# A change to a kernel

A Trainium2 kernel in raw Bass. Each change is traced through the code before it is run; then its result is given, and at the end why.

## The inputs

From the reference program:

~~~python
D_MODEL = 1024
BATCH = 1
SEQ = 256
DEPTH = 2
CHUNK = 64
HG_HEADS = 4
HG_DK = 128
HG_W = HG_HEADS * HG_DK
RET_HEADS = 4
RET_DK = 128
RET_DV = 256
RET_QK = RET_HEADS * RET_DK
RET_V = RET_HEADS * RET_DV
ML_HEADS = 4
ML_DK = 128
ML_DV = 256
ML_QK = ML_HEADS * ML_DK
ML_V = ML_HEADS * ML_DV
CONV_W = 4
D_FF = 4 * D_MODEL
EPS = 1e-6
GATE_CAP = 15.0
ROPE_BASE = 10000.0
N_EVEN = (DEPTH + 1) // 2
N_ODD = DEPTH // 2
EVEN_IN = 4 * HG_W + 2 * RET_QK + 2 * RET_V
EVEN_OUT = HG_W + RET_V
ODD_IN = 2 * ML_QK + 2 * ML_V + 2 * ML_HEADS
DEPTH_2 = 1
N_HEADS = 8
HEAD_DIM = 128
ATTN_WIDTH = N_HEADS * HEAD_DIM
CONV_WIDTH = 1024
CONV_K = 3
MOBA_BLOCK = 256
MOBA_TOPK = 3
Q_CHUNK = 8
N_BUCKETS = 32
MAX_DISTANCE = 128
IN_WIDTHS = (ATTN_WIDTH, ATTN_WIDTH, ATTN_WIDTH, ATTN_WIDTH,
             CONV_WIDTH, CONV_WIDTH, CONV_WIDTH, CONV_WIDTH,
             D_MODEL, D_MODEL)
IN_COLS = sum(IN_WIDTHS)
IN_OFFSETS = tuple(int(o) for o in np.cumsum(IN_WIDTHS)[:-1])
def setup_inputs(seed=0):
    out = dict(first_inputs(seed))
    for name, value in second_inputs(seed + 1).items():
        if name != "x":
            out[name + "_2"] = value
    return out
def setup_inputs(seed=0):
    import zlib
    import numpy as np
    out = dict(_drawn_inputs(seed))
    spreads = {}
    factors = {'hg_lower_bound': 2.934,
     'od_conv_b': 7.458,
     'norm_g_2': 8.0,
     'rel_bias_2': 64.0,
     'w_o_attn_2': 3.774}
    for name, (base, spread) in spreads.items():
        noise = np.random.default_rng([zlib.crc32(name.encode()), seed]).standard_normal(out[name].shape)
        drawn = base * np.exp(spread * noise) if base else spread * noise
        out[name] = __import__('jax').numpy.asarray(drawn.astype(out[name].dtype))
    for name, factor in factors.items():
        out[name] = (out[name] * factor).astype(out[name].dtype)
    return out
~~~

## The kernel

This version passes the check below. Parts that the changes do not touch are left out, as marked.

~~~python
from contextlib import ExitStack
import numpy as np
import concourse.bass as bass
from concourse import mybir
F32 = mybir.dt.float32
F32R = mybir.dt.float32r
U8 = mybir.dt.uint8
ALU = mybir.AluOpType
ACT = mybir.ActivationFunctionType
AX_X = mybir.AxisListType.X
P = 128
D = 1024
SEQ = 256
KT = D // P
TT = SEQ // P
# ... lines 16 to 44 left out
ROWS1 = 121
# ... lines 46 to 50 left out
    half = P // 2
# ... lines 52 to 205 left out
def build(nc, a, out):
    ctx = ExitStack()
    with ctx:
# ... lines 209 to 237 left out
        ident = place("ident", (P, P), F32)
        col1 = place("col1", (P, ROWS1), F32)
# ... lines 240 to 264 left out
        PS = [ctx.enter_context(nc.psum_tensor(f"bank{i}", [P, 512], F32)) for i in range(8)]
        scratch_dram = nc.dram_tensor("bias_scratch", (ATT_HEADS, 384), F32, kind="Internal").ap()
        gate_dram = nc.dram_tensor("gate_scratch", (1, D), F32, kind="Internal").ap()
        names = (
            "raw0 raw1 raw2 raw3 raw_q0 raw_q1 raw_q2 raw_h0 hi hi_first hi_piece hi_half lo_piece lo_dve used evac_act evac_dve "
            "up_half up_low up_sum x_row x_hsq x_hb d_x0 d_x1 d_ident d_rows d_small d_tables d_causal d_wg d_u d_bias d_out d_grow d_gate piece fin_c "
            "const d_masks masks cols colsT step_dve lo_ada mod x_ssq x_sd x_rs den_fold den_sum x_own x_w x_n x_t ada_sum h_back hh hl hpart h_scaled x_rs0 x_bc0 wk hturn "
# ... lines 272 to 278 left out
        S = {n: ctx.enter_context(nc.semaphore("s_" + n)) for n in names}
        raw_sem = [S["raw0"], S["raw1"], S["raw2"], S["raw3"]]
        block = ctx.enter_context(nc.Block())
        wf = work[:, :, :].rearrange("p k t -> p (k t)")
# ... lines 283 to 290 left out
        rows1, rows2 = ar[:, 10240:10368], ar[:, 10368:10496]
# ... lines 292 to 315 left out
        gT, MT = wf[0:HEADS, 0:SEQ], wf[0:HEADS, SEQ:2 * SEQ]
# ... lines 317 to 326 left out
        work_t = wf.rearrange("p (t d) -> p t d", t=TT)
        hh, hl = hx[:, :, 0, :], hx[:, :, 1, :]
# ... lines 329 to 375 left out
        def den_total(g):
            return wf[:, 512 + 512 * g:1024 + 512 * g]
# ... lines 378 to 383 left out
        def half_of(half):
            return slice(512 * half, 512 * (half + 1))
# ... lines 386 to 411 left out
        def wait_evac(eng, u, t=None):
# ... lines 413 to 433 left out
            if u in OWN and t is not raw:
                if u == OWN[0]:
                    return hx_flat[:, 0:UELEMS] if t is wh else hx_flat[:, UELEMS:2 * UELEMS]
                return (wh_end if t is wh else wl_end)[:, :]
            return t[:, u % RING, :]
        def slot(t, u):
            return part(t, u).rearrange("p (k c) -> p k c", k=SLABS[UNITS[u][0]])
        def wait_home(eng, u):
            if u in OWN:
                wait_used(eng, last_of("ma"))
                eng.wait_ge(S["lg"], ATT_HEADS)
                eng.wait_ge(S["p"], ATT_HEADS)
                eng.wait_ge(S["pt"], ATT_HEADS)
            elif u >= RING:
                wait_used(eng, u - RING)
        def pieces_landed(u):
            return (S["raw_q0"], S["raw_q1"], S["raw_q2"], raw_sem[0]) if u == 0 else (S["raw_h0"], raw_sem[1])
        def piece_of(u, n):
            w = KT // len(pieces_landed(u))
            return slice(w * n, w * n + w)
        def bank(u):
            return PS[BANK_OF[u]]
        def wide_bank(u, g):
            return PS[PAIR_OF[u][g]]
        def wide_home(u, g):
            role, i = UNITS[u][4:]
            if role in ("aq", "ak", "ag"):
                return {"aq": a_q, "ak": a_k, "ag": a_g}[role][:, 2 * i + g, :]
            return (c_u if role == "cc" else c_t)[:, g * SEQ:(g + 1) * SEQ]
        def wait_wide(eng, b):
            wait_evac(eng, max(u for u in WIDE_OF if b in PAIR_OF[u]))
        def up_block(u, g):
            layer, i = UPS.index(UNITS[u][4]), UNITS[u][5]
            n = 2 * (i - 2) + g
            return 28 * layer + n, PS[(0, 1, 3, 2)[n % 4]]
        def up_home(i):
            return wf[:, 512 * (i % RING):512 * (i % RING + 1)]
        def up_before(u):
            v = next((w for w in range(u - 1, -1, -1) if UNITS[w][0] != "C"), None)
# ... lines 473 to 480 stand in the diff
                    eng.dma_start(rel_in, a["rel_bias"]).then_inc(S["d_small"], 16)
                    eng.dma_start(onehot, a["tbl"][0:32, T_ONEHOT:T_ONEHOT + SEQ]).then_inc(S["d_small"], 16)
                if u == 6:
                    eng.dma_start(mask_rows, a["tbl"][:, T_MASKS:T_END]).then_inc(S["d_masks"], 16)
                if u == RING:
                    eng.dma_start(tables[:, :], a["tbl"][:, 0:T_CAUSAL]).then_inc(S["d_tables"], 16)
                if u == 8:
                    eng.dma_start(wg[:, :, :],
                                  a["od_w_in"][:, 3072:3080].rearrange("(k p) c -> p k c", p=P)).then_inc(S["d_wg"], 16)
                    eng.dma_start(gzb[:, :], a["gate_b"].broadcast_to([P, 8])).then_inc(S["d_wg"], 16)
                if u == at("mv"):
                    eng.wait_ge(S["y_ret"], 2)
                    eng.dma_start(tables[:, 0:384], a["tbl"][:, T_CAUSAL:T_CAUSAL + 384]).then_inc(S["d_causal"], 16)
                for n, (v, i) in enumerate((("up0", 3), ("up0", 8), ("up1", 3), ("up1", 8))):
                    if u == at(v, i):
                        if n % 2 == 0:
                            eng.wait_ge(S["yl_turn"], turn_count(n, len(TURNS[n]) - 1))
                        else:
                            eng.wait_ge(S["x_n"], 4 * n)
                        src = a["rows1"]
                        eng.dma_start(grow, bass.AP(tensor=src.tensor, offset=src.offset + P * (16 * n + 8),
                                                    ap=[[0, P], [1, D]])).then_inc(S["d_grow"], 16)
                if u == at("aq", 1):
                    eng.wait_ge(S["mod"], 12)
                    eng.dma_start(gate_dram.rearrange("o (k p) -> p (o k)", p=P), mod[:, 16:24],
                                  allow_slow_non_contiguous=True).then_inc(S["d_gate"], 16)
                if u == at("out5"):
                    eng.wait_ge(S["aout"], ATT_HEADS)
                    eng.wait_ge(S["d_gate"], 16)
                    eng.dma_start(fin_gate, gate_dram.broadcast_to([P, D])).then_inc(S["d_gain"], 16)
                    eng.dma_start(fin_gain, a["final_gain"].broadcast_to([P, D])).then_inc(S["d_gain"], 16)
                if u == at("av"):
                    eng.wait_ge(S["warg"], HEADS)
                    eng.wait_ge(S["gbm"], 1)
                    eng.wait_ge(S["d_u"], 16)
                    src = scratch_dram
                    eng.dma_start(bias[:, :, :], bass.AP(tensor=src.tensor, offset=src.offset,
                                                         ap=[[1, P], [384, ATT_HEADS], [1, SEQ]])).then_inc(S["d_bias"], 16)
                if u >= RING:
                    wait_low(eng, u - RING)
                if u < 2:
# ... lines 522 to 527 stand in the diff
                for half, done in enumerate((S["fin_act"], S["fin_dve"])):
                    if (t, half) != (1, 0):
                        eng.wait_ge(done, t + 1)
                        eng.dma_start(out[t * P:(t + 1) * P, half_of(half)], fin_t[:, t, half_of(half)]).then_inc(S["d_out"], 16)
            eng.wait_ge(S["d_out"], 64)
        @block.tensor
        def _(eng):
            def mm(o, l, r, start, stop):
                return eng.matmul(o, l, r, start=start, stop=stop, skip_group_check=True)
            def a_first(u):
                def both(w, h, k, first=False, last=False):
                    for g in range(2):
# ... lines 540 to 545 stand in the diff
                        eng.wait_ge(S["hi_piece"], n)
                    else:
                        eng.wait_ge(S["hi"], SPLIT_OF[u] + 1)
                    for k in range(2 * n, 2 * n + 2):
                        eng.wait_ge(S["hh"], k + 1)
                        both(slot(wh, u), hh, k, first=k == 0)
                    if n < 3:
                        eng.wait_ge(S["lo_piece"], n + 1)
                    else:
                        wait_low(eng, u)
                    for k in range(2 * n, 2 * n + 2):
                        both(slot(wl, u), hh, k)
                    for k in range(2 * n, 2 * n + 2):
                        eng.wait_ge(S["hl"], k + 1)
                        m = both(slot(wh, u), hl, k, last=k == KT - 1)
                m.then_inc(S["used"], 1)
            def t_first(u, n):
                if n not in LATE:
                    x_turn(n, 0)
                for t in range(TT):
                    dst = PS[t][:, :]
                    wait_bank(eng, u, t)
                    for k in range(KT):
                        v = u + k // 4
                        if t == 0 and k % 4 == 0:
                            eng.wait_ge(S["hi"], SPLIT_OF[v] + 1)
                            wait_low(eng, v)
                        eng.wait_ge(S["hh"], h_count(n, t, k))
                        mm(dst, hh[:, k, tokens(t)], slot(wh, v)[:, k % 4, :], k == 0, False)
                        mm(dst, hh[:, k, tokens(t)], slot(wl, v)[:, k % 4, :], False, False)
                    for k in range(KT):
                        if (t, k) == (0, 4):
                            x_turn(n, 1)
                        v = u + k // 4
                        eng.wait_ge(S["hl"], h_count(n, t, k))
                        m = mm(dst, hl[:, k, tokens(t)], slot(wh, v)[:, k % 4, :], False, k == KT - 1)
                        if (t, k) == (1, 3):
                            m.then_inc(S["used"], 1)
                    m.then_inc(S["t0"] if t == 0 else S["used"], 1)
            def hidden_turn(layer):
                eng.wait_ge(S["sq"], 16 * layer + 2)
                for i in range(2):
                    for g in range(2):
                        for t in range(TT):
                            c = 512 * t + P * (2 * i + g)
                            m = eng.transpose(hidden_turned(i)[:, g * SEQ + t * P:g * SEQ + (t + 1) * P], wf[:, c:c + P], ident[:, :])
# ... lines 592 to 630 left out
            def f_low_last(u):
                w_hi, w_lo, o = slot(wh, u), slot(wl, u), bank(u)
                wait_bank(eng, u, BANK_OF[u])
                for n in range(2):
# ... lines 635 to 638 left out
                    for g in range(2):
                        for k in range(4 * n, 4 * n + 4):
                            c, dst = slice(g * P, (g + 1) * P), o[:, g * SEQ:(g + 1) * SEQ]
                            mm(dst, w_hi[:, k, c], hh[:, k, :], (g, k) == (0, 0), False)
                            mm(dst, w_hi[:, k, c], hl[:, k, :], False, False)
# ... lines 644 to 650 left out
            def f_forward(u):
                w_hi, w_lo, o = slot(wh, u), slot(wl, u), bank(u)
                wait_bank(eng, u, BANK_OF[u])
                for g in range(2):
                    for k in range(KT):
                        c, dst = slice(g * P, (g + 1) * P), o[:, g * SEQ:(g + 1) * SEQ]
                        mm(dst, w_hi[:, k, c], hh[:, k, :], k == 0, False)
                        mm(dst, w_hi[:, k, c], hl[:, k, :], False, False)
# ... lines 659 to 663 left out
            def t_forward(u):
                k0 = 4 * (UNITS[u][5] % 2)
                w_hi, w_lo = slot(wh, u), slot(wl, u)
                for t in range(TT):
# ... lines 668 to 670 left out
                    h_hi, h_lo = hh[:, :, c], hl[:, :, c]
# ... lines 672 to 684 left out
            def b_part(u, t, half, first, last):
# ... lines 686 to 688 left out
                for k in range(2):
                    y_hi, y_lo = yh[:, kt + k, t * P:(t + 1) * P], yl[:, kt + k, t * P:(t + 1) * P]
                    mm(acc(t, half)[:, :], y_hi, w_hi[:, k, half_of(half)], first and k == 0, False)
                    mm(acc(t, half)[:, :], y_hi, w_lo[:, k, half_of(half)], False, False)
                    m = mm(acc(t, half)[:, :], y_lo, w_hi[:, k, half_of(half)], False, last and k == 1)
# ... lines 694 to 715 left out
            def merged_turn(t):
                for half in range(2):
                    eng.wait_ge(S["merged"], 2 * t + half + 1)
                    for j in range(4):
                        m = eng.transpose(m_bank(t, half)[:, j * P:(j + 1) * P],
                                          merged[:, t, 512 * half + j * P:512 * half + (j + 1) * P], ident[:, :])
                    m.then_inc(S["mturn"], 1)
            def b_last():
                first = at("out6")
                for t in range(TT):
                    eng.wait_ge(S["yl6"], 2 * t + 2)
                    for half in range(2):
                        if (t, half) == (1, 1):
                            continue
                        for u in range(first, NU):
                            if (t, half) == (0, 0):
                                eng.wait_ge(S["hi"], SPLIT_OF[u] + 1)
                                wait_low(eng, u)
                            m = b_part(u, t, half, u == first, u == NU - 1)
                        m.then_inc(S["acc"], 1)
                        if (t, half) == (0, 0):
                            merged_turn(1)
                for piece in range(2):
                    for u in range(first, NU):
                        m = b_piece(u, piece, u == first, u == NU - 1)
                        if piece == 1:
                            m.then_inc(S["used"], 1)
                    if piece == 0:
                        m.then_inc(S["piece"], 1)
            def b_piece(u, piece, first, last):
                i, dst = UNITS[u][5], end_piece(piece)
                for k in range(2):
                    w_hi, w_lo = slot(wh, u)[:, k, end_columns(piece)], slot(wl, u)[:, k, end_columns(piece)]
                    y_hi, y_lo = yh[:, 2 * i + k, P:2 * P], yl[:, 2 * i + k, P:2 * P]
                    mm(dst, y_hi, w_hi, first and k == 0, False)
                    mm(dst, y_hi, w_lo, False, False)
                    m = mm(dst, y_lo, w_hi, False, last and k == 1)
                return m
            def x_turn(n, t):
                for k in range(KT):
                    if k % 4 == 0:
                        if n in LATE:
                            eng.wait_ge(S["x_n"], x_count(n, t, k // 4))
                        else:
                            eng.wait_ge(S["x_w"], 2 * t + k // 4 + 1)
                    src = x if n in LATE else work_t
# ... lines 762 to 777 stand in the diff
                    m = mm(PS[7][:, tokens(t)], rs[:, t:t + 1].broadcast_to([P, P]), ident[:, :], True, True)
                m.then_inc(S["x_bc0"], 1)
            def idle_products(n):
                for _ in range(n):
                    mm(PS[1][:, 0:SEQ], ones[:, 0:1].broadcast_to([P, P]), ones[:, 0:1].broadcast_to([P, SEQ]), True, True)
# ... lines 783 to 789 stand in the diff
                eng.transpose(PS[3][:, SEQ:SEQ + ROWS2], rows2[0:ROWS2, :], ident[0:ROWS2, 0:ROWS2])
                mm(PS[3][0:ATT_HEADS, 0:SEQ], rel_in, onehot, True, True).then_inc(S["colsT"], 1)
            def level_scores(i):
                half, lv = items[i]
                dst = PS[2 + i % 2]
                if i >= 2:
                    eng.wait_ge(S["pred"], i - 1)
                eng.wait_ge(S["z"], lv + 1)
                z = z_at(lv)
                if lv == 7:
                    for h in range(2):
                        q, k = g_qk[:, 2 * half + h, 0, :], g_qk[:, 2 * half + h, 1, :]
                        mm(dst[:, 2 * h * P:(2 * h + 1) * P], k[:, 0:P], q[:, 0:P], True, True)
                        m = mm(dst[:, (2 * h + 1) * P:(2 * h + 2) * P], z[:, 2 * half + h, 0:P], q[:, P:2 * P], True, True)
                else:
                    for h in range(HEADS):
                        m = mm(dst[:, h * P:(h + 1) * P], z[:, h, 0:P], z[:, h, P:2 * P], True, True)
                m.then_inc(S["smm"], 1)
            def gated_out():
                eng.wait_ge(S["pred"], len(items))
                for t in range(TT):
                    for h in range(HEADS):
                        dst, d = PS[2 + t][:, h * DK:(h + 1) * DK], slice(h * DK, (h + 1) * DK)
                        if t == 0:
                            m = mm(dst, wf[:, (2 * h) * P:(2 * h + 1) * P], g_v[:, 0, d], True, True)
                        else:
                            mm(dst, wf[:, 1024 + h * P:1024 + (h + 1) * P], g_v[:, 0, d], True, False)
                            m = mm(dst, wf[:, (2 * h + 1) * P:(2 * h + 2) * P], g_v[:, 1, d], False, True)
                    m.then_inc(S["hout"], 1)
            def ret_scores():
                eng.wait_ge(S["rope"], 4)
                for h in range(HEADS):
                    rq, rk = r_qk[:, h, 0, :], r_qk[:, h, 1, :]
                    mm(PS[4 + h][:, 0:SEQ], rk[:, 0:P], rq, True, True)
                    m = mm(PS[4 + h][:, SEQ:SEQ + P], rk[:, P:2 * P], rq[:, P:2 * P], True, True)
                m.then_inc(S["rmm"], 1)
            def values_out(dst, t, v, h, probs):
                d = slice(h * RET_DV, (h + 1) * RET_DV)
                if t == 0:
                    return mm(dst, probs[:, 0:P], v[:, 0, d], True, True)
                mm(dst, probs[:, P:2 * P], v[:, 0, d], True, False)
                return mm(dst, probs[:, 2 * P:3 * P], v[:, 1, d], False, True)
            def turn(p, j):
# ... lines 833 to 836 left out
                for n, b in enumerate(blocks):
                    for t in range(TT):
                        c = b - 8 if hg else b
                        m = eng.transpose(bank_j[:, n * SEQ + t * P:n * SEQ + (t + 1) * P],
                                          src[:, t, c * P:(c + 1) * P], ident[:, :])
# ... lines 842 to 857 left out
            def gate_rows():
                eng.wait_ge(S["g"], 1)
                for tt in range(TT):
                    m = eng.transpose(PS[7][0:HEADS, tt * P:(tt + 1) * P], gg[:, tt, :], ident[:, :])
                m.then_inc(S["gT"], 1)
            def gate_max(j):
                if j == 0:
                    eng.wait_ge(S["M"], 2)
                for h in (2 * j, 2 * j + 1):
                    mm(PS[5 + j][:, (h % 2) * SEQ:(h % 2 + 1) * SEQ],
                       ident[:, h:h + 1].broadcast_to([P, P]), wf[:, SEQ:2 * SEQ], True, True)
                if j == 1:
                    for tt in range(TT):
                        m = eng.transpose(PS[7][:, 256 + 4 * tt:260 + 4 * tt], MT[:, tt * P:(tt + 1) * P],
                                          ident[0:HEADS, 0:HEADS])
# ... lines 873 to 898 left out
            def att_turn(h):
# ... lines 900 to 904 left out
                pr = wf[:, 384 * (h % 2):384 * (h % 2 + 1)]
                for j in range(3):
                    m = eng.transpose(PS[4][:, j * P:(j + 1) * P], pr[:, j * P:(j + 1) * P], ident[:, :])
                m.then_inc(S["tr"], 1)
            def att_out(h):
# ... lines 910 to 912 left out
                pt, o = wf[:, 768 + 384 * (h % 2):768 + 384 * (h % 2 + 1)], PS[6]
# ... lines 914 to 1006 left out
        def _(eng):
            steps = [0]
            def link(ins):
                steps[0] += 1
                ins.then_inc(S["step_dve"], 1)
                eng.wait_ge(S["step_dve"], steps[0])
# ... lines 1013 to 1041 left out
            def x_root(n, t):
                eng.wait_ge(S["x_sd"], 2 * n + t + 1)
                return eng.reciprocal(rs[:, t:t + 1], sd[:, t:t + 1])
# ... lines 1045 to 1056 left out
            def prenorm_first():
                eng.wait_ge(S["colsT"], 1)
                tensor(col1[:, :], PS[2][:, 0:ROWS1]).then_inc(S["cols"], 1)
                eng.wait_ge(S["cols"], 1)
                for n in range(4):
                    split_piece(n)
                    eng.wait_ge(S["hh"], 2 * n + 2)
                    for k in (2 * n, 2 * n + 1):
                        stt(hl[:, k, :], x_bank(k), gain(0, k), hh[:, k, :].bitcast(F32), ALU.mult,
                            ALU.subtract).then_inc(S["hl"], 1)
                x_root(0, 0).then_inc(S["x_rs0"], 1)
# ... lines 1068 to 1072 left out
            def first_root_row():
                x_root(0, 1).then_inc(S["x_rs0"], 1)
                eng.wait_ge(S["x_bc0"], 1)
                link(tensor(x_row0, PS[7][:, 0:SEQ]))
            def root_back():
                link(tt(back_pick, ident[:, :], x_row0[:, SEQ - 1:P - 1:-1], ALU.mult))
                link(eng.tensor_reduce(rs[:, 24:25], back_pick, AX_X, ALU.add))
            def y_gain(p, t, half):
                eng.wait_ge(S["ysq"], 4 * p + 2 * t + half + 1)
                return tt(yg[:, t, half_of(half)], acc(t, half)[:, :], grow[:, half_of(half)], ALU.mult)
            def x_new(p, t, last_gain):
# ... lines 1084 to 1086 left out
                for half in range(2):
                    stt(x[:, t, half_of(half)], yg[:, t, half_of(half)], rs[:, 2 + t:3 + t], x[:, t, half_of(half)],
                        ALU.mult, ALU.add).then_inc(S["x_n"], 1)
            def x_scaled(n, t):
                link(x_root(n, t))
                for half in range(2):
                    ts(work_t[:, t, half_of(half)], x[:, t, half_of(half)], rs[:, t:t + 1], None, ALU.mult).then_inc(S["x_w"], 1)
            def h_low(n, t, part):
                eng.wait_ge(S["hh"], h_count(n, t, 4 * part + 3))
                if n in LATE:
                    for k in range(4 * part, 4 * part + 4):
                        stt(hl[:, k, tokens(t)], x_half(t, k), gain(n, k), hh[:, k, tokens(t)].bitcast(F32), ALU.mult,
                            ALU.subtract).then_inc(S["hl"], 1)
                else:
                    c = slice(4 * part, 4 * part + 4)
                    for k in range(4 * part, 4 * part + 4):
                        m = ts(h_shift[:, k, tokens(t)], x_half(t, k), gain(n, k), mod[:, k:k + 1], ALU.mult, ALU.add)
                    link(m)
                    tt(hl[:, c, tokens(t)], h_shift[:, c, tokens(t)], hh[:, c, tokens(t)].bitcast(F32),
                       ALU.subtract).then_inc(S["hl"], 4)
            def hand_over(n, u):
                p = n - 1
                eng.wait_ge(S["d_grow"], 16 * n)
                y_gain(p, 0, 0)
                x_new(p, 0, y_gain(p, 0, 1))
                if n not in LATE:
                    x_scaled(n, 0)
                y_gain(p, 1, 0)
                if n in LATE:
                    h_low(n, 0, 0)
                    x_new(p, 1, y_gain(p, 1, 1))
                    h_low(n, 0, 1)
                    x_root(n, 0).then_inc(S["x_rs"], 1)
                    split(u + 2)
                    h_low(n, 1, 0)
                    h_low(n, 1, 1)
                    x_root(n, 1).then_inc(S["x_rs"], 1)
                    eng.wait_ge(S["x_rs"], 2 * n)
                    for t in range(TT):
                        ts(row_part[:, tokens(t)], ident[:, :], rs[:, t:t + 1], None, ALU.mult).then_inc(S["x_own"], 1)
                else:
                    x_new(p, 1, y_gain(p, 1, 1))
                    h_low(n, 0, 0)
                    x_root(n, 1).then_inc(S["x_rs"], 1)
                    h_low(n, 0, 1)
                    h_low(n, 1, 0)
                    h_low(n, 1, 1)
                    split(u + 2)
                if n == 2:
                    eng.wait_ge(S["hl"], h_count(n, 1, KT - 1))
                    tt(work[:, :, :], hh[:, :, :].bitcast(F32), hl[:, :, :].bitcast(F32), ALU.add).then_inc(S["wk"], 1)
# ... lines 1138 to 1143 stand in the diff
                link(tt(lbs[:, 2, :], low[0], low[1], ALU.max))
                link(tt(lbs[:, 2, :], lbs[:, 2, :], low[2], ALU.max))
                for r in range(3):
                    tt(lb[:, r, :], low[r], lbs[:, 2, :], ALU.subtract).then_inc(S["low"], 1)
            def small_columns():
                eng.wait_ge(S["colsT"], 2)
                tensor(col2[:, :], PS[3][:, SEQ:SEQ + ROWS2]).then_inc(S["cols"], 1)
                tensor(u_row[:, P - 1:P - 1 + SEQ], PS[3][0:ATT_HEADS, 0:SEQ]).then_inc(S["u"], 1)
            prenorm_first()
            def rope(u):
                i, which = UNITS[u][5], 0 if UNITS[u][4] == "rq" else 1
                dst = r_qk[:, 2 * i:2 * i + 2, which, :]
                j, swapped = rope_at(u)
                ps = bank(u)[:, :].rearrange("p (h t) -> p h t", h=2)
                def both(x):
                    return x.unsqueeze(1).broadcast_to([P, 2, SEQ])
                if j == 0:
                    eng.wait_ge(S["d_tables"], 16)
                    turns = tables[:, 0:2 * SEQ].rearrange("p (c t) -> p c t", c=2)
                    link(tt(turns, turns, both(x_row0), ALU.mult))
                eng.wait_ge(S["swap"], 2 * j + 2)
                tt(dst, ps, both(cosT), ALU.mult).then_inc(S["evac_dve"], 1)
                link(tt(swapped, swapped, both(sinT), ALU.mult))
                tt(dst, dst, swapped, ALU.add).then_inc(S["rope"], 1)
            def conv_taps(u):
                i = UNITS[u][5]
                pair = QK_ORDER[i]
                ps = m_raw[:, i, :, :]
                wait_evac(eng, u)
                link(tt(ps, ps, x_rms(2), ALU.mult))
                for j in range(4):
                    for g in range(2):
                        c = 2 * pair + g
                        w = col1[:, R_CONVW + 8 * (3 - j) + c:R_CONVW + 8 * (3 - j) + c + 1]
                        y = m_qk[:, c, :]
                        if j == 0:
                            m = ts(y, ps[:, g, :], w, col1[:, R_CONVB + c:R_CONVB + c + 1], ALU.mult, ALU.add)
                        else:
                            m = stt(y[:, j:], ps[:, g, 0:SEQ - j], w, y[:, j:], ALU.mult, ALU.add)
# ... lines 1183 to 1249 left out
            def level_pick(i):
# ... lines 1251 to 1257 left out
                if lv == 8:
                    tensor(wf[:, 1024:1536], ps).then_inc(S["pred"], 1)
                elif lv == 7:
                    eng.copy_predicated(
                        wf[:, half * 512:(half + 1) * 512].rearrange("p (n t) -> p n t", n=2),
                        masks[:, 7:9, :].rearrange("p l t -> p (l t)").unsqueeze(1).broadcast_to([P, 2, SEQ]),
                        ps.rearrange("p (n t) -> p n t", n=2)).then_inc(S["pred"], 1)
                else:
                    m = LEVELS[lv]
                    eng.copy_predicated(
                        wf[:, 0:1024].rearrange("p (h n w) -> p h n w", h=HEADS, w=2 * m)[:, :, :, m:2 * m],
                        masks[:, lv, :].rearrange("p (n w) -> p n w", w=m).unsqueeze(1).broadcast_to([P, HEADS, P // m, m]),
                        ps.rearrange("p (h n w) -> p h n w", h=HEADS, w=m)).then_inc(S["pred"], 1)
            def att_logits(h):
# ... lines 1272 to 1276 left out
                o, ps = wf[:, 384 * (h % 2):384 * (h % 2 + 1)], PS[(2, 7)[h % 2]]
# ... lines 1278 to 1286 left out
            def att_norm(h):
                eng.wait_ge(S["aexp"], h + 1)
                o = wf[:, 384 * (h % 2):384 * (h % 2 + 1)]
# ... lines 1290 to 1297 left out
            def hidden_low(layer, i):
# ... lines 1299 to 1301 left out
                tt(flat2(yl, i % RING), wf[:, 512 * (i % RING):512 * (i % RING + 1)], flat2(yh, i % RING).bitcast(F32),
# ... lines 1303 to 1306 left out
            def merge(t):
                for half in range(2):
                    c = half_of(half)
# ... lines 1310 to 1330 left out
            def before(u):
# ... lines 1332 to 1358 left out
                if u == at("mqk", 1):
# ... lines 1360 to 1364 left out
                    eng.memset(wf[:, SEQ:2 * SEQ], 0.0).then_inc(S["M"], 1)
# ... lines 1366 to 1397 left out
                if u == at("mog", 1):
                    for g in range(2):
                        own = den_total(g).rearrange("p (n s) -> p n s", n=4)
                        eng.wait_ge(S["den_sum"], g + 1)
                        link(tt(own, own, ident[:, :].unsqueeze(1).broadcast_to([P, 4, P]), ALU.mult))
# ... lines 1403 to 1437 left out
            for u in range(-AHEAD, NU):
# ... lines 1439 to 1508 left out
                elif role == "ada":
# ... lines 1510 to 1512 left out
                    link(tt(total, total, ident[:, :].unsqueeze(1).broadcast_to([P, 2, P]), ALU.mult))
                    link(eng.tensor_reduce(mod[:, c], total, AX_X, ALU.add))
                    tt(mod[:, c], mod[:, c], col2[:, R2_BADA + 2 * i:R2_BADA + 2 * i + 2], ALU.add).then_inc(S["mod"], 1)
                    if i == 7:
                        eng.wait_ge(S["mod"], 8)
                        link(stt(gs[:, :], mod[:, KT:2 * KT], 1.0, col2[:, R2_NORM:R2_NORM + KT], ALU.add, ALU.mult))
                elif role in ("up0", "up1"):
                    def halves(t):
                        return t.rearrange("p (g t) -> p g t", g=2)
                    for g in range(2):
                        n, o = up_block(u, g)
                        c = slice(g * SEQ, (g + 1) * SEQ)
                        eng.wait_ge(S["up_low"], n + 1)
                        tt(up_home(i)[:, c], o[:, 0:SEQ], up_home(i)[:, c], ALU.add).then_inc(S["up_sum"], 1)
                    eng.wait_ge(S["up_sum"], n + 1)
                    stt(halves(up_home(i)), halves(up_home(i)), 0.0, x_rms(1 if role == "up0" else 3),
                        ALU.max, ALU.mult).then_inc(S["evac_dve"], 1)
                elif role in WIDE:
                    eng.wait_ge(S["wide"], WIDE_OF[u] + 1)
                    for g in range(2):
                        m = tt(wide_home(u, g), wide_bank(u, g)[:, 0:SEQ], wide_home(u, g), ALU.add)
                    m.then_inc(S["evac_dve"], 1)
                if role == "cx":
                    short_conv(u)
                elif role == "cb":
                    wait_evac(eng, u)
                    tt(c_y[:, 2 * i:2 * i + 2, :].rearrange("p k t -> p (k t)"), c_t,
                       c_y[:, 2 * i:2 * i + 2, :].rearrange("p k t -> p (k t)"), ALU.mult).then_inc(S["c_gated"], 1)
                for lv in levels_of(u + 1):
                    level_queries(lv)
                v = up_before(u)
                if v is not None:
                    hidden_low(0 if UNITS[v][4] == "up0" else 1, UNITS[v][5])
                if u == at("hf", 1):
                    wait_evac(eng, u)
                    for h in range(HEADS):
                        m = ts(g_b[:, h * SEQ:(h + 1) * SEQ], g_qk[:, h, 1, :], lbs[:, 1, h:h + 1], lbs[:, 0, h:h + 1],
                               ALU.mult, ALU.add)
                    m.then_inc(S["f"], 1)
# ... lines 1552 to 1559 stand in the diff
                    wait_evac(eng, u, 1)
                    for h in (2, 3):
                        for t in range(TT):
                            m = scaled_gate(r_gate[:, t, h * RET_DV:(h + 1) * RET_DV], r_bank(t, h), rs[:, 8 + 4 * t + h:9 + 4 * t + h])
                    m.then_inc(S["y_ret"], 1)
                if u == at("hgate"):
                    for j in range(4):
                        turn_low(0, j)
                if u == last_of("out4"):
                    eng.wait_ge(S["yl_pool"], 4)
                    for t in range(TT):
                        for half in range(2):
                            wait_acc(eng, 4, t, half)
                            tensor(y_conv[:, t, half_of(half)], acc(t, half)[:, :]).then_inc(S["acc_free4"], 1)
                if role == "mc" and i % 2 == 1:
                    eng.wait_ge(S["acc_free4"], 4)
                    for t in range(TT):
                        c = half_of(i // 2)
                        wait_evac(eng, u, t)
                        m = tt(o_mc[:, t, c], o_mc[:, t, c], y_conv[:, t, c], ALU.mult)
                    if i == 3:
                        link(m)
            eng.wait_ge(S["d_gain"], 32)
            def gained(t):
                eng.wait_ge(S["fin_x"], 2 * t + 1)
                tt(fin_p[:, t, half_of(0)], x[:, t, half_of(0)], fin_gain[:, half_of(0)], ALU.mult).then_inc(S["fin_g"], 1)
            def add_gated(t, c, o):
                link(tt(fin_p[:, t, c], o, fin_gate[:, c], ALU.mult))
                tt(x[:, t, c], x[:, t, c], fin_p[:, t, c], ALU.add).then_inc(S["fin_x"], 1)
            for t in range(TT):
                for half in range(2):
                    if (t, half) != (1, 1):
                        wait_acc(eng, 6, t, half)
                        add_gated(t, half_of(half), acc(t, half)[:, :])
                    else:
                        eng.wait_ge(S["piece"], 1)
                        add_gated(1, end_columns(0), end_piece(0))
                        gained(1)
                        wait_used(eng, NU - 1)
                        add_gated(1, end_columns(1), end_piece(1))
                if t == 0:
                    gained(0)
                eng.wait_ge(S["fin_sd"], t + 1)
                eng.reciprocal(rs[:, 8 + t:9 + t], sd[:, 10 + t:11 + t]).then_inc(S["fin_rs"], 1)
                eng.wait_ge(S["fin_rs"], t + 1)
                c = half_of(1)
                stt(fin_t[:, t, c], x[:, t, c], rs[:, 8 + t:9 + t], fin_gain[:, c], ALU.mult,
                    ALU.mult).then_inc(S["fin_dve"], 1)
        @block.scalar
        def _(eng):
            def act(o, x, f, **more):
                return eng.activation(o, x, f, **more)
            def high(u):
                eng.wait_ge(raw_sem[u % RING], 16 * (u // RING + 1))
                wait_home(eng, u)
                eng.copy(part(wh, u), part(raw, u)).then_inc(S["hi"], 1)
            def root(o, stat, n):
                return act(o, stat, ACT.Sqrt, scale=1.0 / n, bias=eps[:, 0:1])
            def squares(o, x, col, done):
                act(o, x, ACT.Square, accum_out=st[:, col:col + 1]).then_inc(done, 1)
            def x_root(n, t):
                squares(junk_x[:, t, :], x[:, t, :], 4 + t, S["x_ssq"])
                eng.wait_ge(S["x_ssq"], 2 * n + t + 1)
                root(sd[:, t:t + 1], st[:, 4 + t:5 + t], D).then_inc(S["x_sd"], 1)
            def x_root_halves(n):
                eng.wait_ge(S["x_n"], x_count(n, 0, 0))
                squares(junk_x[:, 0, half_of(0)], x[:, 0, half_of(0)], 24, S["x_hsq"])
                eng.wait_ge(S["x_hsq"], 1)
                act(st[:, 26:27], st[:, 24:25], ACT.Identity, scale=1.0 / D, bias=eps[:, 0:1]).then_inc(S["x_hb"], 1)
                eng.wait_ge(S["x_n"], x_count(n, 0, 1))
                squares(junk_x[:, 0, half_of(1)], x[:, 0, half_of(1)], 25, S["x_ssq"])
                eng.wait_ge(S["x_ssq"], 2 * n + 1)
                eng.wait_ge(S["x_hb"], 1)
                act(sd[:, 0:1], st[:, 25:26], ACT.Sqrt, scale=1.0 / D, bias=st[:, 26:27]).then_inc(S["x_sd"], 1)
            def high_piece(u, n):
                of = len(pieces_landed(u))
                c = slice(n * UELEMS // of, (n + 1) * UELEMS // of)
                eng.wait_ge(pieces_landed(u)[n], 16)
# ... lines 1638 to 1656 stand in the diff
                if half == 0:
                    eng.wait_ge(S["ysq"], 4 * p + 2 * t + 1)
                    act(st[:, 8 + t:9 + t], st[:, 2 * t:2 * t + 1], ACT.Identity, scale=1.0 / D,
                        bias=eps[:, 0:1]).then_inc(S["yb"], 1)
                else:
                    eng.wait_ge(S["ysq"], 4 * p + 2 * t + 2)
                    eng.wait_ge(S["yb"], 2 * p + t + 1)
                    act(sd[:, 2 + t:3 + t], st[:, 2 * t + 1:2 * t + 2], ACT.Sqrt, scale=1.0 / D,
                        bias=st[:, 8 + t:9 + t]).then_inc(S["ysd"], 1)
            def h_high(n, t):
                for k in range(KT):
                    if k % 4 == 0:
                        eng.wait_ge(S["x_t"], 4 * n + 2 * t + k // 4 + 1)
                    if n in LATE:
                        c = R_NORM + 16 * n + k
                        m = act(hh[:, k, tokens(t)], x_half(t, k), ACT.Copy, scale=col1[:, c:c + 1])
                    else:
                        m = act(hh[:, k, tokens(t)], x_half(t, k), ACT.Identity, scale=gs[:, k:k + 1], bias=mod[:, k:k + 1])
                    m.then_inc(S["hh"], 1)
            def hand_over(n, u):
                p = n - 1
                y_squares(p, 0, 0)
                y_squares(p, 0, 1)
                if n in LATE:
                    y_squares(p, 1, 0)
                    h_high(n, 0)
                    y_squares(p, 1, 1)
                    eng.wait_ge(S["x_n"], x_count(n, 0, 1))
                    x_root(n, 0)
                    high(u + 2)
                    h_high(n, 1)
                    eng.wait_ge(S["x_n"], x_count(n, 1, 1))
                    x_root(n, 1)
                else:
                    x_root_halves(n)
                    y_squares(p, 1, 0)
                    y_squares(p, 1, 1)
                    h_high(n, 0)
                    eng.wait_ge(S["x_n"], x_count(n, 1, 1))
                    x_root(n, 1)
                    eng.wait_ge(S["x_rs"], 2 * len(LATE) + 1)
                    for half in range(2):
                        act(work_t[:, 1, half_of(half)], x[:, 1, half_of(half)], ACT.Copy, scale=rs[:, 1:2]).then_inc(S["x_w"], 1)
# ... lines 1700 to 1720 left out
            eng.dma_start(ident[:, :], a["tbl"][:, T_IDENT:T_IDENT + P]).then_inc(S["d_ident"], 16)
            eng.dma_start(rows1[0:ROWS1, :], a["rows1"]).then_inc(S["d_rows"], 16)
# ... lines 1723 to 1751 left out
            def t_evac(u, t):
# ... lines 1753 to 1766 left out
                if role in ("uw0", "uw1"):
                    m = act(wf[:, half_of(t)], x_in, ACT.Relu, scale=rs[:, t:t + 1])
                else:
                    dst = {"hi": g_v, "hgate": g_gate, "rv": r_v, "rgate": r_gate, "mv": m_v, "mog": m_og, "av": a_v,
                           "mc": o_mc, "ma": merged}[role]
                    o = dst[:, t, half_of(i // 2)]
# ... lines 1773 to 1789 left out
            def before(u):
# ... lines 1791 to 1849 left out
                for h in range(ATT_HEADS):
                    if u == a_unit(h) + 4:
# ... lines 1852 to 1854 left out
                        eng.copy(wf[:, 768 + 384 * (h % 2):768 + 384 * (h % 2 + 1)], PS[4][:, 0:384]).then_inc(S["pt"], 1)
                for h in range(ATT_HEADS):
                    if u == a_unit(h) + 2:
                        eng.wait_ge(S["mxn"], h + 1)
                        o = wf[:, 384 * (h % 2):384 * (h % 2 + 1)]
# ... lines 1860 to 1862 left out
            for u in range(-AHEAD, NU):
# ... lines 1864 to 1915 left out
                elif role in ("uw0", "uw1") and u in SECOND:
                    for t in range(TT):
                        wait_evac(eng, u, t)
                        act(wf[:, half_of(t)], wf[:, half_of(t)], ACT.Square).then_inc(S["sq"], 1)
                elif UNITS[u][0] == "T" and i % 2 == 1 and u not in SECOND:
                    for t in range(u in (at("hi", 1), at("mv", 3), at("mog", 1)), TT):
                        t_evac(u, t)
                    if u == at("mog", 1):
                        for t in range(TT):
                            eng.wait_ge(S["og_raw"], t + 1)
                            o = m_og[:, t, half_of(0)]
# ... lines 1927 to 1963 left out
            for t in range(TT):
                for half in range(2):
                    c = half_of(half)
# ... lines 1967 to 1987 left out
                act(fin_t[:, t, half_of(0)], fin_p[:, t, half_of(0)], ACT.Copy,
                    scale=rs[:, 8 + t:9 + t]).then_inc(S["fin_act"], 1)
                if t == 1:
                    eng.wait_ge(S["fin_act"], 2)
                    eng.dma_start(out[P:2 * P, half_of(0)], fin_t[:, 1, half_of(0)]).then_inc(S["d_out"], 16)
        @block.gpsimd
        def _(eng):
# ... lines 1995 to 2003 left out
            for part, (h, done) in enumerate(((hh, "hh"), (hl, "hl"))):
# ... lines 2005 to 2024 left out
def kernel(**inputs):
# ... lines 2026 to 2031 left out
    arrays = {
        "x": x["x"][0], "tbl": tbl,
        "rows1": rows(x["norm_g"], x["hg_lower_bound"], x["ev_hg_norm_g"], x["ev_ret_norm_g"], x["od_conv_w"],
# ... lines 2035 to 2051 left out
~~~

## The check

Each version is built for the chip and then run in the instruction-level simulator with its race detector on. The run must end, and the outputs must be finite and agree with the reference within bounds. A version can fail by a data race, a semaphore race, a deadlock, NaN or inf, wrong values, a read of memory that it has not written, or a refusal by the build. The simulator fills memory that was never written with NaN and refuses most reads of bytes that still belong to an earlier tile. The race detector takes semaphore waits and drains, with what follows from them, as order. Queue order serves between TensorE's matmuls and transposes, except in the row-tile case below; on another engine it does not order a compute instruction's write after an earlier compute instruction's read, whatever the distance. It also counts as data races, when nothing orders them, two engines on one PSUM bank and 32-partition quadrant, reads included; two matmuls from different row tiles of one tiling mode into one bank and quadrant; and two Pool instructions in which different Q7 cores both read or both write the same 16 partitions, the cores being counted from each operand's start partition. A wait on an engine's compute instruction covers its earlier compute instructions. Most reads of SBUF or PSUM bytes last written under another tensor's name are refused, padding included.

## Change 1, to the kernel above

~~~diff
--- before.py
+++ after.py
@@ -473,8 +473,10 @@
             return v if UNITS[u][4] != "ada" and v is not None and UNITS[v][4] in UPS else None
         @block.sync
         def _(eng):
-            eng.dma_start(x[:, 0, :], a["x"][0:P, :]).then_inc(S["d_x0"], 16)
-            eng.dma_start(x[:, 1, :], a["x"][P:2 * P, :]).then_inc(S["d_x1"], 16)
+            def residual(half):
+                eng.dma_start(x[:, :, half_of(half)], a["x"].rearrange("(t p) d -> p t d", p=P)[:, :, half_of(half)]).then_inc(
+                    (S["d_x0"], S["d_x1"])[half], 16)
+            residual(0)
             for u in range(NU):
                 if u == 3:
                     eng.dma_start(rows2[0:ROWS2, :], a["rows2"]).then_inc(S["d_small"], 16)
@@ -522,6 +524,8 @@
                     for n, landed in enumerate(pieces_landed(u)):
                         c = piece_of(u, n)
                         eng.dma_start(slot(raw, u)[:, c, :], unit_src(u)[:, c, :]).then_inc(landed, 16)
+                        if (u, n) == (0, 0):
+                            residual(1)
                 else:
                     eng.dma_start(slot(raw, u), unit_src(u)).then_inc(raw_sem[u % RING], 16)
             for t in range(TT):
@@ -540,6 +544,8 @@
                         m = mm(bank(u)[:, g * SEQ:(g + 1) * SEQ], w[:, k, g * P:(g + 1) * P], h[:, k, :], first and g == 0, last)
                     return m
                 for n in range(4):
+                    if n == 1:
+                        x_turn_first(1)
                     if n == 0:
                         eng.wait_ge(S["hi_first"], 1)
                     elif n < 3:
@@ -762,16 +768,13 @@
                     m = eng.transpose(x_half(t, k), src[:, t, k * P:(k + 1) * P], ident[:, :])
                     if k % 4 == 3:
                         m.then_inc(S["x_t"], 1)
-            def x_turn_first():
-                for t in range(TT):
-                    if t == 1:
-                        eng.wait_ge(S["d_rows"], 16)
-                        eng.transpose(PS[2][:, 0:ROWS1], rows1[0:ROWS1, :], ident[0:ROWS1, 0:ROWS1]).then_inc(S["colsT"], 1)
-                    eng.wait_ge((S["d_x0"], S["d_x1"])[t], 16)
-                    for k in range(KT):
+            def x_turn_first(half):
+                eng.wait_ge((S["d_x0"], S["d_x1"])[half], 16)
+                for k in range(4 * half, 4 * half + 4):
+                    for t in range(TT):
                         m = eng.transpose(x_bank(k)[:, t * P:(t + 1) * P], x[:, t, k * P:(k + 1) * P], ident[:, :])
-                        if t == 1 and k % 2 == 1:
-                            m.then_inc(S["x_t"], 1)
+                    if k % 2 == 1:
+                        m.then_inc(S["x_t"], 1)
             def root_spread():
                 eng.wait_ge(S["x_rs0"], 2)
                 for t in range(TT):
@@ -783,7 +786,9 @@
             eng.wait_ge(S["const"], 1)
             idle_products(4)
             eng.wait_ge(S["d_ident"], 16)
-            x_turn_first()
+            eng.wait_ge(S["d_rows"], 16)
+            eng.transpose(PS[2][:, 0:ROWS1], rows1[0:ROWS1, :], ident[0:ROWS1, 0:ROWS1]).then_inc(S["colsT"], 1)
+            x_turn_first(0)
             eng.wait_ge(S["const"], 2)
             def small_turn():
                 eng.wait_ge(S["d_small"], 16 * 3)
@@ -1138,6 +1143,7 @@
             eng.memset(ones[:, :], 1.0).then_inc(S["const"], 1)
             eng.memset(eps[:, :], EPS).then_inc(S["const"], 1)
             link(eng.memset(u_row, -MASKED))
+            link(eng.memset(wf[:, 0:1024], 0.0))
             tensor = eng.tensor_copy
             low = [col1[:, R_LOWER + HEADS * r:R_LOWER + HEADS * (r + 1)] for r in range(3)]
             def lower_columns():
@@ -1552,8 +1558,6 @@
                     eng.wait_ge(S["f"], 1)
                     ts(g_qk[:, :, 1, :], g_b.rearrange("p (h t) -> p h t", h=HEADS), -1.0, 1.0, ALU.mult,
                        ALU.add).then_inc(S["k_hg"], 1)
-                    eng.wait_ge(S["hl"], KT)
-                    link(eng.memset(wf[:, 0:1024], 0.0))
                 if u == at("hq", 1):
                     wait_evac(eng, u)
                 if u == at("rgate", 3):
@@ -1638,19 +1642,19 @@
                 done = S["hi"] if n == of - 1 else S["hi_piece"] if u == 0 else S["hi_half"]
                 eng.copy(part(wh, u)[:, c], part(raw, u)[:, c]).then_inc(done, 1)
             def prenorm_first():
-                eng.wait_ge(S["d_x0"], 16)
-                x_root(0, 0)
                 eng.wait_ge(S["cols"], 1)
-                for n in (0, 1, 2, 3):
+                for n in range(4):
                     eng.wait_ge(S["x_t"], n + 1)
                     for k in (2 * n, 2 * n + 1):
                         act(hh[:, k, :], x_bank(k), ACT.Copy, scale=col1[:, R_NORM + k:R_NORM + k + 1]).then_inc(S["hh"], 1)
                     if n:
                         high_piece(0, n)
+                eng.wait_ge(S["d_x0"], 16)
+                eng.wait_ge(S["d_x1"], 16)
+                x_root(0, 0)
                 high_piece(1, 0)
+                x_root(0, 1)
                 high_piece(1, 1)
-                eng.wait_ge(S["d_x1"], 16)
-                x_root(0, 1)
             def y_squares(p, t, half):
                 wait_acc(eng, p, t, half)
                 squares(junk_y[:, 2 * t + half, :], acc(t, half)[:, :], 2 * t + half, S["ysq"])
~~~

### Trace

1. The hunks in order:
 - sync: the two x loads by token tile become two loads by column half; the second is issued after the first raw piece of unit 0. Semaphores d_x0, d_x1.
 - `a_first`: `x_turn_first(1)` is called at n == 1.
 - `x_turn_first(half)`: turns four k blocks for both t; x_t is still raised at odd k.
 - tensor start: the rows1 transpose into PS[2] moves ahead of the x transposes.
 - vector start: `link(eng.memset(wf[:, 0:1024], 0.0))` is added; the memset in the gate branch and its `hl >= KT` wait go.
 - scalar `prenorm_first`: x_root(0, 0) moves after the hh loop, x_root(0, 1) moves ahead of `high_piece(1, 1)`, and both wait for both loads.

2. The loads. `residual(0)` writes `x[:, :, 0:512]` from `a["x"]` viewed as p t d; `residual(1)` writes columns 512 to 1023. Token t*128+p lands at `x[p, t]`, as before. Both sides are 128 x 2 x 512 with a contiguous last dim, and the partition is dim 0 on the SBUF side. Each semaphore gets one 16, and the Trainium skill on DMA says the full 16 means all data landed. For u = 0 the sync queue meets no wait before the raw pieces, so `residual(1)` is always issued.

3. Column agreement. `x_turn_first(0)` waits d_x0 and reads k = 0..3, columns 0 to 511. `x_turn_first(1)` waits d_x1 and reads k = 4..7, columns 512 to 1023. Both t are inside each half. Coverage is exact.

4. x_t counts. First call: k=1 gives 1, k=3 gives 2. Second: k=5 gives 3, k=7 gives 4. The scalar loop waits for n+1 and reads k = 2n, 2n+1, so each wait covers exactly the blocks it needs. Since m is the t = 1 transpose and TensorE completes in program order, t = 0 is covered as well.

5. Can the split deadlock? TensorE n=0 needs hi_first, hh 1 and 2, lo_piece 1, hl 1 and 2. Scalar gives hh 1, 2 after cols = 1 and x_t 1; cols comes from vector after colsT, which TensorE now raises before any x transpose. Vector's trip 0 gives `split_piece(0)` and hl 1, 2, needing hh 2. None of the printed waits asks for x_t 3. TensorE then turns half 1; scalar trip 1 used x_t 2, already raised, and produces hi_piece 1. Trip 2 waits x_t 3, raised before TensorE's own wait on hi_piece 1. The last trip needs x_t 4, raised by the same call. The body of `split_piece` is left out, but its index order is unchanged. No cycle appears.

6. Is `x_turn_first(1)` run twice? `a_first` waits hi_first, hi_piece and lo_piece, which belong to unit 0's four pieces, while unit 1 uses hi_half. One call fits these counts.

7. Banks: could the late transposes hit a bank being read, or unit 0's accumulation? `x_bank` is left out. The earlier version let scalar read blocks 0, 1 while TensorE was still writing blocks 2 to 7, so the passing check forces pairs into banks that later pairs do not share. It also began `bank(0)` matmuls while scalar and vector read blocks 2 to 7, so `bank(0)` lies outside them. Transposes of blocks 4 to 7 hence touch neither the banks being read nor the open group; a start flag clears bits only in its own bank, by the Trainium skill on PSUM.

8. PS[2]. Formerly rows1's transpose came after all t = 0 transposes and vector read it during t = 1 ones, so PS[2] is not an x bank for either order. Vector's read of `PS[2][:, 0:ROWS1]` raises cols, scalar waits it before hh, and TensorE waits hh before the products. The new place keeps that chain, and rows1 and ident are waited for through d_rows and d_ident first.

9. Scalar order. x_root(0,0) reads all of `x[:, 0, :]`, needing both halves; both waits stand ahead of it, and x_root(0,1) follows. x_ssq reaches 1 then 2 against waits of 1 and 2; x_sd likewise. `eps` comes from vector memsets ahead of the col1 copy that raises cols, so it is written. `high_piece(1,0)`, root, `high_piece(1,1)` leave hi at 1 then 2 as before. Vector's `x_root(0, 0)` waits x_sd 1, which now arrives only after the hh loop; scalar itself waits for hl nowhere in that loop, and the hl 1 and 2 that TensorE waits for before it raises x_t 3 come from vector ahead of its `x_root(0, 0)`, so it always arrives.

10. The memset is the sharpest move. `wf[:, 0:1024]` must be zero when `copy_predicated` fills only picked elements. `link` waits step_dve, so the write is complete before vector goes on, and the count is kept by `steps`. Readers and writers through pred come after k_hg, well behind it.

11. Does anything write this half of wf between kernel start and `hf`,1? Printed writers: level picks, up_home, att rows, den_total, MT, `work_t` in non-LATE hand-overs, and `work` at n == 2; all belong to later units. The first prenorm transposes x itself, so work is no longer its staging, which also explains why the hl wait can go. Two unseen names remain: `junk_x`, which scalar's squares now write after the memset, and `back_pick`. If either lay in these bytes, stale nonzero data would survive into the level matrix and the values would be wrong. Their definitions are left out; no printed wf view names them.

12. Would dropping `hl >= KT` unorder something else? It followed vector's own increments, and the f wait ahead of it in the same branch, on a later vector compute instruction, covers the earlier hl writes. In the same branch the k_hg write waits f separately. Later users on other engines wait pred, whose increments follow the memset on vector with its completion waited.

13. Weighing: the transposes, loads, counts and bank use all close. The riskiest access is the early memset of wf, closed in the printed lines by `link` and by the absence of any printed wf writer before the level picks; the scratch homes stay a residual doubt, pointing to wrong values. The forecast is that the version passes.

Verdict before the run: it passes the check (chance of passing: 66 in 100).

### Result

The version passed the check.

## Why change 1 passed

A near version failed with a data race:

~~~text
PsumBankConflict: PSUM bank conflict (core 0): Activation READ(bank4) and the earlier PE WRITE(bank4) both use PSUM bank 4, partitions 0-31, and nothing orders them: the earlier instruction is PE instruction #9 and engine Activation is only synchronized with PE instructions through #7.
Prior Instruction I-487 :  PE Matmult out=[dt.float32@bank4_set+384:[[512, 128], [1, 128]]] in=[dt.float32@ident_68_set:[[128, 128], [1, 128]], dt.float32@x_52_set+1152:[[2048, 128], [1, 128]]] start_tensor_calc=True stop_tensor_calc=True is_transpose=True tile_size=(128, 128) tile_position=(0, 0)  update:S[s_x_t]++1
[cut]
~~~

From that version to this one:

~~~diff
--- before.py
+++ after.py
@@ -774,5 +774,6 @@
                     for t in range(TT):
                         m = eng.transpose(x_bank(k)[:, t * P:(t + 1) * P], x[:, t, k * P:(k + 1) * P], ident[:, :])
-                    m.then_inc(S["x_t"], 1)
+                    if k % 2 == 1:
+                        m.then_inc(S["x_t"], 1)
             def root_spread():
                 eng.wait_ge(S["x_rs0"], 2)
@@ -1643,7 +1644,7 @@
             def prenorm_first():
                 eng.wait_ge(S["cols"], 1)
-                for n in (0, 1, 2, 3):
+                for n in range(4):
+                    eng.wait_ge(S["x_t"], n + 1)
                     for k in (2 * n, 2 * n + 1):
-                        eng.wait_ge(S["x_t"], k + 1)
                         act(hh[:, k, :], x_bank(k), ACT.Copy, scale=col1[:, R_NORM + k:R_NORM + k + 1]).then_inc(S["hh"], 1)
                     if n:
~~~

The easiest break was the pairing of `x_t` with PSUM banks. The near version raised `x_t` after every block and scalar waited for `k + 1` before reading block k.

In the message the PE write reads `x_52_set+1152`. With 2048 elements per partition, that is t = 1 (1024) plus block k = 1 (128). It writes bank 4 from column 384. Block 1 therefore fills the right half of bank 4, columns 256 to 511. The Activation read of bank 4, likely the `ACT.Copy` of block 0, was ordered only through PE #7, likely block 0's t = 1 transpose. Block 1's transposes, up to #9, were still open.

The deciding rule is in the check and the message: two engines on one bank and quadrant with nothing ordering them. The Trainium skill's PSUM page says such a read against a TensorE write collides even at disjoint columns.

Here `if k % 2 == 1:` raises `x_t` only after both blocks and both t, and `eng.wait_ge(S["x_t"], n + 1)` precedes both reads of the pair. The old kernel's increment at `t == 1 and k % 2 == 1` gave the same cover. Later transposes must then use other banks, as the passing old kernel already read early pairs while later blocks were being written. A chip run of either version: not run.

The trace in hindsight. Steps 4 and 7 decide it: `x_t` counts whole pairs, and pairs keep to their own banks.

Step 5, "None of the printed waits asks for x_t 3", holds for trips 0 and 1 only: scalar asks for 3 at n = 2, as the step itself says later.

Step 11, "work is no longer its staging", is false: the old `x_turn_first` already read `x[:, t, k * P:(k + 1) * P]`. Its "Two unseen names remain" is too few: `x_row0`, written in `first_root_row`, has an unprinted home too. Its list of printed writers is also short: it leaves out the scalar writes of uw0 and uw1, `act(wf[:, half_of(t)], x_in, ACT.Relu, scale=rs[:, t:t + 1])` and the `ACT.Square` in place on the same columns.

Steps 5, 6, 7, 8 and 11 lean on left-out lines or on the old kernel's pass. The pass settles, in the simulator, the doubt about stale values in `wf[:, 0:1024]` and that about a cycle.

To carry over. When transposes into PSUM are reordered or their semaphore is made finer, check that each wait releasing a reader covers every TensorE write into that reader's bank and quadrants that is not itself ordered behind the read, not only those into its own columns.
